# Indexer-query rotation: a second swap buffer and an earlier start for the first rotation and the weight splits

A Trainium2 kernel in raw Bass, reviewed for correctness before it was run.

## The reference

~~~python
import jax, jax.numpy as jnp
from jax import lax
import numpy as np
D_MODEL = 1024
BATCH = 1
SEQ = 1024
DEPTH = 2
DEC_BATCH = 8
DEC_SEQ = 8
PAST_LEN = 1024
PAGE_SIZE = 128
N_MIXERS = 2
N_A_LAYERS = (DEPTH + 1) // 2
N_B_LAYERS = DEPTH // 2
P_DIM = 256
EPS = 1e-6
ROPE_THETA = 10000.0
CHUNK = 128
A_WIDTH = 2 * D_MODEL
A_GROUPS = 8
A_GROUP_DIM = A_WIDTH // A_GROUPS
N_HEADS = 8
HEAD_DIM = D_MODEL // N_HEADS
N_KV_HEADS = 2
B_WIDTH = N_HEADS * HEAD_DIM
KV_WIDTH = N_KV_HEADS * HEAD_DIM
IDX_HEADS = 8
IDX_DIM = 64
TOPK_MAX = 256
Q_BLOCK = 128
B_SPLITS = (B_WIDTH, KV_WIDTH, KV_WIDTH, IDX_HEADS * IDX_DIM, IDX_DIM, IDX_HEADS, B_WIDTH)
B_IN = sum(B_SPLITS)
kernel_name = 'hybrid_gmlp_dsa_decode_step'
def rmsnorm(x, g):
    xf = x.astype(jnp.float32)
    r = lax.rsqrt(jnp.mean(xf * xf, axis=-1, keepdims=True) + EPS)
    return (xf * r).astype(x.dtype) * g
def rope(x, pos):
    half = x.shape[-1] // 2
    inv = ROPE_THETA ** (-jnp.arange(half, dtype=jnp.float32) / half)
    ang = pos.astype(jnp.float32)[:, None] * inv[None, :]
    cos = jnp.cos(ang)[:, None, :]
    sin = jnp.sin(ang)[:, None, :]
    x1, x2 = x[..., :half], x[..., half:]
    return jnp.concatenate([x1 * cos - x2 * sin, x2 * cos + x1 * sin], axis=-1).astype(x.dtype)
def mixer_a(h, w_in, w_s, b_s, g_v, w_out):
    bsz, t, _ = h.shape
    u, v, z = jnp.split(h @ w_in, 3, axis=-1)
    v = rmsnorm(v, g_v)
    c = min(t, CHUNK)
    n_chunks = t // c
    causal = jnp.tril(jnp.ones((c, c), dtype=bool))
    ws = jnp.where(causal[None], w_s[:, :c, :c], jnp.zeros((), w_s.dtype))
    vc = v.reshape(bsz, n_chunks, c, A_GROUPS, A_GROUP_DIM)
    mixed = jnp.einsum('gts,bnsgd->bntgd', ws, vc) + b_s[:, :c].T[None, None, :, :, None]
    y = u * mixed.reshape(bsz, t, A_WIDTH) * jax.nn.silu(z)
    return y @ w_out, v
def project_b(h, pos, w_in, g_q, g_k, g_ik):
    bsz, t, _ = h.shape
    pts = np.cumsum(B_SPLITS)[:-1].tolist()
    q, k, v, iq, ik, iw, z = jnp.split(h @ w_in, pts, axis=-1)
    q = rope(rmsnorm(q.reshape(bsz, t, N_HEADS, HEAD_DIM), g_q), pos)
    k = rope(rmsnorm(k.reshape(bsz, t, N_KV_HEADS, HEAD_DIM), g_k), pos)
    v = v.reshape(bsz, t, N_KV_HEADS, HEAD_DIM)
    iq = rope(iq.reshape(bsz, t, IDX_HEADS, IDX_DIM), pos)
    ik = rope(rmsnorm(ik, g_ik)[:, :, None, :], pos)[:, :, 0, :]
    return q, k, v, iq, ik, iw, z
def indexer_scores(iq, iw, ik):
    s = jax.nn.relu(jnp.einsum('bthd,bsd->bths', iq, ik).astype(jnp.float32))
    return jnp.einsum('bths,bth->bts', s, iw.astype(jnp.float32)) * (IDX_DIM ** -0.5 * IDX_HEADS ** -0.5)
def attend_selected(q, k_sel, v_sel, valid):
    bsz, t, h, d = q.shape
    qg = q.reshape(bsz, t, N_KV_HEADS, h // N_KV_HEADS, d)
    s = jnp.einsum('btgrd,btkgd->btgrk', qg, k_sel).astype(jnp.float32) * (d ** -0.5)
    s = jnp.where(valid[:, :, None, None, :], s, -jnp.inf)
    p = jax.nn.softmax(s, axis=-1).astype(v_sel.dtype)
    o = jnp.einsum('btgrk,btkgd->btgrd', p, v_sel)
    return o.reshape(bsz, t, h * d)
def dsa_prompt(q, k, v, iq, ik, iw):
    bsz, s = q.shape[:2]
    topk = min(TOPK_MAX, s // 4)
    n_blocks = s // Q_BLOCK
    key_pos = jnp.arange(s)
    bi = jnp.arange(bsz)[:, None, None]
    def block(i):
        start = i * Q_BLOCK
        qb = lax.dynamic_slice_in_dim(q, start, Q_BLOCK, axis=1)
        iqb = lax.dynamic_slice_in_dim(iq, start, Q_BLOCK, axis=1)
        iwb = lax.dynamic_slice_in_dim(iw, start, Q_BLOCK, axis=1)
        qpos = start + jnp.arange(Q_BLOCK)
        sc = indexer_scores(iqb, iwb, ik)
        adm = key_pos[None, :] <= qpos[:, None]
        sc = jnp.where(adm[None], sc, -jnp.inf)
        _, idx = lax.top_k(sc, topk)
        valid = idx <= qpos[None, :, None]
        return attend_selected(qb, k[bi, idx], v[bi, idx], valid)
    out = lax.map(block, jnp.arange(n_blocks))
    return out.transpose(1, 0, 2, 3).reshape(bsz, s, B_WIDTH)
def dsa_sample(q, k_new, v_new, iq, ik_new, iw, cache_k, cache_v, cache_ik, page_table, layer):
    db, t = q.shape[:2]
    n_pages = page_table.shape[1]
    past = n_pages * PAGE_SIZE
    L = past + t
    topk = min(TOPK_MAX, L // 4)
    ik_past = cache_ik[page_table, layer].reshape(db, past, IDX_DIM)
    ik_all = jnp.concatenate([ik_past, ik_new], axis=1)
    sc = indexer_scores(iq, iw, ik_all)
    qpos = past + jnp.arange(t)
    adm = jnp.arange(L)[None, :] <= qpos[:, None]
    sc = jnp.where(adm[None], sc, -jnp.inf)
    _, idx = lax.top_k(sc, topk)
    valid = idx <= qpos[None, :, None]
    from_past = idx < past
    pidx = jnp.minimum(idx, past - 1)
    phys = jnp.take_along_axis(page_table, (pidx // PAGE_SIZE).reshape(db, t * topk), axis=1).reshape(db, t, topk)
    slot = pidx % PAGE_SIZE
    nidx = jnp.clip(idx - past, 0, t - 1)
    bi = jnp.arange(db)[:, None, None]
    sel = from_past[..., None, None]
    k_sel = jnp.where(sel, cache_k[phys, layer, slot], k_new[bi, nidx])
    v_sel = jnp.where(sel, cache_v[phys, layer, slot], v_new[bi, nidx])
    return attend_selected(q, k_sel, v_sel, valid)
def per_layer_embed(x, p, g, w_gate, w_pe):
    return x + jax.nn.sigmoid(rmsnorm(x, g) @ w_gate) * (p @ w_pe)
def setup_inputs(seed: int = 0) -> dict:
    key = jax.random.key(seed)
    ks = jax.random.split(key, 24)
    n_pages = PAST_LEN // PAGE_SIZE
    n_pool = (DEC_BATCH * n_pages * 5) // 4
    nrm = lambda k, shape, scale=1.0: jax.random.normal(k, shape, jnp.float32) * scale
    page_table = jax.random.permutation(ks[5], n_pool)[:DEC_BATCH * n_pages].reshape(DEC_BATCH, n_pages).astype(jnp.int32)
    return {
        'x_prompt': nrm(ks[0], (BATCH, SEQ, D_MODEL)),
        'x_sample': nrm(ks[1], (DEC_BATCH, DEC_SEQ, D_MODEL)),
        'cache_k': nrm(ks[2], (n_pool, N_B_LAYERS, PAGE_SIZE, N_KV_HEADS, HEAD_DIM)),
        'cache_v': nrm(ks[3], (n_pool, N_B_LAYERS, PAGE_SIZE, N_KV_HEADS, HEAD_DIM)),
        'cache_ik': nrm(ks[4], (n_pool, N_B_LAYERS, PAGE_SIZE, IDX_DIM)),
        'page_table': page_table,
        'p_prompt': nrm(ks[6], (DEPTH, BATCH, SEQ, P_DIM)),
        'p_sample': nrm(ks[7], (DEPTH, DEC_BATCH, DEC_SEQ, P_DIM)),
        'g_norm': 1.0 + nrm(ks[8], (DEPTH, D_MODEL), 0.05),
        'w_in_a': nrm(ks[9], (N_A_LAYERS, D_MODEL, 3 * A_WIDTH), D_MODEL ** -0.5),
        'w_s_a': nrm(ks[10], (N_A_LAYERS, A_GROUPS, CHUNK, CHUNK), CHUNK ** -0.5),
        'b_s_a': 1.0 + nrm(ks[11], (N_A_LAYERS, A_GROUPS, CHUNK), 0.1),
        'g_v_a': 1.0 + nrm(ks[12], (N_A_LAYERS, A_WIDTH), 0.05),
        'w_out_a': nrm(ks[13], (N_A_LAYERS, A_WIDTH, D_MODEL), A_WIDTH ** -0.5),
        'w_in_b': nrm(ks[14], (N_B_LAYERS, D_MODEL, B_IN), D_MODEL ** -0.5),
        'g_q_b': 1.0 + nrm(ks[15], (N_B_LAYERS, HEAD_DIM), 0.05),
        'g_k_b': 1.0 + nrm(ks[16], (N_B_LAYERS, HEAD_DIM), 0.05),
        'g_ik_b': 1.0 + nrm(ks[17], (N_B_LAYERS, IDX_DIM), 0.05),
        'w_out_b': nrm(ks[18], (N_B_LAYERS, B_WIDTH, D_MODEL), B_WIDTH ** -0.5),
        'g_pe': 1.0 + nrm(ks[19], (DEPTH, D_MODEL), 0.05),
        'w_pe_gate': nrm(ks[20], (DEPTH, D_MODEL, D_MODEL), D_MODEL ** -0.5),
        'w_pe_proj': nrm(ks[21], (DEPTH, P_DIM, D_MODEL), P_DIM ** -0.5),
    }
def reference(x_prompt, x_sample, cache_k, cache_v, cache_ik, page_table, p_prompt, p_sample,
              g_norm, w_in_a, w_s_a, b_s_a, g_v_a, w_out_a, w_in_b, g_q_b, g_k_b, g_ik_b, w_out_b,
              g_pe, w_pe_gate, w_pe_proj):
    yp, ys = x_prompt, x_sample
    past = page_table.shape[1] * PAGE_SIZE
    pos_p = jnp.arange(x_prompt.shape[1])
    pos_s = past + jnp.arange(x_sample.shape[1])
    kp_l, vp_l, ikp_l, ks_l, vs_l, iks_l, cv_l = [], [], [], [], [], [], []
    for i in range(DEPTH):
        j = i // N_MIXERS
        hp = rmsnorm(yp, g_norm[i])
        hs = rmsnorm(ys, g_norm[i])
        if i % N_MIXERS == 0:
            op, _ = mixer_a(hp, w_in_a[j], w_s_a[j], b_s_a[j], g_v_a[j], w_out_a[j])
            os_, v_rows = mixer_a(hs, w_in_a[j], w_s_a[j], b_s_a[j], g_v_a[j], w_out_a[j])
            cv_l.append(v_rows)
        else:
            q, k, v, iq, ik, iw, z = project_b(hp, pos_p, w_in_b[j], g_q_b[j], g_k_b[j], g_ik_b[j])
            op = (dsa_prompt(q, k, v, iq, ik, iw) * jax.nn.silu(z)) @ w_out_b[j]
            kp_l.append(k)
            vp_l.append(v)
            ikp_l.append(ik)
            q, k, v, iq, ik, iw, z = project_b(hs, pos_s, w_in_b[j], g_q_b[j], g_k_b[j], g_ik_b[j])
            att = dsa_sample(q, k, v, iq, ik, iw, cache_k, cache_v, cache_ik, page_table, j)
            os_ = (att * jax.nn.silu(z)) @ w_out_b[j]
            ks_l.append(k)
            vs_l.append(v)
            iks_l.append(ik)
        yp = per_layer_embed(yp + op, p_prompt[i], g_pe[i], w_pe_gate[i], w_pe_proj[i])
        ys = per_layer_embed(ys + os_, p_sample[i], g_pe[i], w_pe_gate[i], w_pe_proj[i])
    k_prompt = jnp.stack(kp_l, axis=1)
    v_prompt = jnp.stack(vp_l, axis=1)
    ik_prompt = jnp.stack(ikp_l, axis=1)
    k_sample = jnp.stack(ks_l, axis=1)
    v_sample = jnp.stack(vs_l, axis=1)
    ik_sample = jnp.stack(iks_l, axis=1)
    chunk_v_sample = jnp.stack(cv_l, axis=1)
    return (yp, ys, k_prompt, v_prompt, ik_prompt, k_sample, v_sample, ik_sample, chunk_v_sample)
_drawn_inputs = setup_inputs
def setup_inputs(seed=0):
    import zlib
    import numpy as np
    out = dict(_drawn_inputs(seed))
    spreads = {}
    factors = {'g_q_b': 8.0, 'g_pe': 5.063}
    for name, (base, spread) in spreads.items():
        noise = np.random.default_rng([zlib.crc32(name.encode()), seed]).standard_normal(out[name].shape)
        drawn = base * np.exp(spread * noise) if base else spread * noise
        out[name] = __import__('jax').numpy.asarray(drawn.astype(out[name].dtype))
    for name, factor in factors.items():
        out[name] = (out[name] * factor).astype(out[name].dtype)
    return out
~~~

## The kernel before

This version passed the check below.

Parts that the change does not touch are left out, as marked.

~~~python
from contextlib import ExitStack
import numpy as np
import concourse.bass as bass
from concourse import mybir
F32 = mybir.dt.float32
F32R = mybir.dt.float32r
BF16 = mybir.dt.bfloat16
I32 = mybir.dt.int32
U32 = mybir.dt.uint32
ALU = mybir.AluOpType
ACT = mybir.ActivationFunctionType
AX = mybir.AxisListType
P = 128
D = 1024
KD = D // P
SEQ, DEC_B, DEC_T = 1024, 8, 8
NS = DEC_B * DEC_T
NT = NS + SEQ
TP = NT + 4
NC3 = TP // 3
CHUNK = 128
NBLK = SEQ // CHUNK
AW = 2 * D
KA = AW // P
NGRP = 8
PD = 256
EPS = 1e-6
THETA = 10000.0
PAGE, NPAGE = 128, 8
PAST = PAGE * NPAGE
NH, DH, NKV, REP = 8, 128, 2, 4
IH, ID = 8, 64
TOPK = 256
SLS = PAST + NS
QOFF, KOFF, VOFF, IQOFF, IKOFF, ZOFF = 0, 1024, 1280, 1536, 2048, 2120
MASKED = -2.0e38
BIG = 1.0e30
BANK = 512
GROUPS = [(0, 576, 4, True, 2), (576, 512, 4, False, 1)]
GW = 576
U_A = [0, 64]
U_GATE = [128, 169]
U_IK, U_IQ, U_K, U_V, U_Q, U_Z, U_O = 136, 137, 141, 143, 145, 153, 161
N_UNITS = 177
# ... lines 45 to 48 left out
def rope_tables(half, heads):
    pos = np.concatenate([np.tile(PAST + np.arange(DEC_T), DEC_B), np.arange(SEQ), np.zeros(TP - NT)])
# ... lines 51 to 75 left out
def hybrid_trunk(nc, x_prompt, x_sample, cache_k, cache_v, cache_ik, page_table, p_prompt, p_sample,
# ... lines 77 to 81 left out
    with ctx:
        def sem(name):
            return ctx.enter_context(nc.semaphore(name))
# ... lines 85 to 90 left out
        def region(start, limit):
            pos = [start]
            def place(name, shape, dt=F32):
                size = int(np.prod(shape[1:])) * mybir.dt.size(dt)
                t = nc.alloc_sbuf_tensor_at(name, shape, dt, offset=pos[0])
                pos[0] += (size + 31) // 32 * 32
                assert pos[0] <= limit, (name, pos[0], limit)
# ... lines 98 to 115 left out
        rbc = fixed("rbc", [P, TP])
        fixed_ptab = nc.alloc_sbuf_tensor_at("ptab", [1, DEC_B * NPAGE], I32, offset=at[0])
        at[0] += 256
        X0 = at[0]
# ... lines 120 to 136 left out
        sqa = rbc
        yhi = nc.alloc_sbuf_tensor_at("yhi", [P, KA, 5 * P], F32R, offset=V0)
        vtmp = [szt, t1a]
        pl = region(Y0, Y0 + KA * GW * 4)
        xlate = pl("xlate", [P, 4, D])
        sqdump = pl("sqdump", [P, D], BF16)
        vdump = nc.alloc_sbuf_tensor_at("vdump", [P, KA, P], F32, offset=Y0)
        v_out = nc.alloc_sbuf_tensor_at("v_out", [NS, AW], F32, offset=Y0 + KA * P * 4)
        wsraw = pl("wsraw", [P, NGRP, P])
        gvb = pl("gvb", [NS, AW])
        xearly = nc.alloc_sbuf_tensor_at("xearly", [P, 5, D], F32, offset=V0)
        def xtile(j):
            return xearly[:, j] if j < 5 else xlate[:, j - 5]
        pl = region(D0, END)
        hhi = pl("hhi", [P, KD, TP], F32R)
        H1 = D0 + KD * TP * 4
        H2 = (END - KD * TP * 4) // 32 * 32
        hlo = nc.alloc_sbuf_tensor_at("hlo", [P, KD, TP], F32R, offset=H2)
        pl = region(H1, H2)
        pst = pl("pst", [P, 9, PD])
        xo = nc.alloc_sbuf_tensor_at("xo", [P, 2, TP], F32, offset=H1)
        pThi = pl("pThi", [P, 2, TP], F32R)
        pTlo = pl("pTlo", [P, 2, TP], F32R)
# ... lines 160 to 166 left out
        ystage = pl("ystage", [P, 2, 9, P])
        pl = region(H1, H2)
        qT = pl("qT", [P, NH, TP])
        sc = pl("sc", [P, block_off(NBLK)])
        scs = pl("scs", [NS, SLS])
        swp = pl("swp", [P, TP])
        tq = pl("tq", [P, TP])
        sqt = pl("sqt", [P, TP])
        caus = pl("caus", [P, 2 * P])
        iwt = pl("iwt", [P, 9, IH])
        qs = pl("qs", [P, 9, NH])
        nqs = pl("nqs", [P, 9, NH])
        repb = pl("repb", [NS, DEC_B, NS], BF16)
        tbit, cand, mbit = (pl(n, [P, 7], U32) for n in ("tbit", "cand", "mbit"))
        bitc = pl("bitc", [P, 7], U32)
        sgn, thr, cnt, need, kth, ge = (pl(n, [P, 7]) for n in ("sgn", "thr", "cnt", "need", "kth", "ge"))
        step = pl("step", [P, 3], I32)
        vdmp = acc[:].bitcast(BF16)[:, 0:TP]
        admp = acc[:].bitcast(BF16)[:, TP:2 * TP]
        pl = region(H1, H1 + NH * TP * 4)
        iqT = pl("iqT", [P, IH // 2, TP])
        csI, snI = pl("csI", [P, TP]), pl("snI", [P, TP])
        ikT = pl("ikT", [P, TP])
        iwT = nc.alloc_sbuf_tensor_at("iwT", [IH, TP], F32, offset=H1 + NH * TP * 4)
        pl = region(X0, X0 + KD * TP * 4)
        ikpg = [pl(f"ikpg{q}", [P, NPAGE // 2, 2, ID]) for q in range(DEC_B)]
        ikTb = [pl(f"ikTb{q}", [P, PAST // 2]) for q in range(2)]
        rels = pl("rels", [P, 2, PAST // 2])
        sbT = pl("sbT", [NS, DEC_B, NS])
        sbw = pl("sbw", [P, DEC_B, NS])
        iqb = pl("iqb", [P, DEC_B, NS])
        ikout = pl("ikout", [P, 9, ID])
        pl = region(X0, X0 + KD * TP * 4)
        csQ, snQ = pl("csQ", [P, TP]), pl("snQ", [P, TP])
        kT = pl("kT", [P, NKV, TP])
        vtok = pl("vtok", [P, 9, NKV * DH])
        qb = pl("qb", [P, DEC_B, NKV, NS])
        ROW = (TP * 4 + 31) // 32 * 32
        swp2, rbc2 = (nc.alloc_sbuf_tensor_at(n, [P, TP], F32, offset=H1 + q * ROW) for q, n in enumerate(("swp2", "rbc2")))
        kout = nc.alloc_sbuf_tensor_at("kout", [P, 9, NKV * DH], F32, offset=H1 + (IH // 2) * TP * 4)
        pl = region(D0, H1)
        PTs = pl("PTs", [P, NBLK, REP, P])
        kpg = [pl(f"kpg{q}", [P, NPAGE, NKV * DH]) for q in range(2)]
        kpg.append(nc.alloc_sbuf_tensor_at("kpg2", [P, NPAGE, NKV * DH], F32, offset=X0))
        rdiag = pl("rdiag", [P, REP, P])
        pl = region(H2, END)
        vpg = [pl(f"vpg{q}", [P, NPAGE, NKV * DH]) for q in range(2)]
        vpg = [[t[:, 0:NPAGE // 2], t[:, NPAGE // 2:]] for t in vpg]
        vpg.append([nc.alloc_sbuf_tensor_at(f"vpg2{q}", [P, NPAGE // 2, NKV * DH], F32, offset=W0 + q * 2 * KD * P * 4)[:]
                    for q in range(2)])
        kTb = pl("kTb", [P, NKV, PAST])
        Ps = pl("Ps", [P, SLS])
        PsT = pl("PsT", [P, 9, NS])
        amx, anb, asm, ars = (pl(n, [P, NBLK * NH]) for n in ("amx", "anb", "asm", "ars"))
        snb, ssm, srs, qcol, nqcol = (pl(n, [P, DEC_B]) for n in ("snb", "ssm", "srs", "qcol", "nqcol"))
        smx, ssn = (pl(n, [NS, 2, DEC_B]) for n in ("smx", "ssn"))
        d8 = pl("d8", [NS, DEC_T])
        bd8 = pl("bd8", [NS, DEC_B])
        qa8 = pl("qa8", [NS, NH, DEC_T])
        rsb = pl("rsb", [P, REP, P])
        heads, fold = rsb[:, 0], rsb[:, 1, 0:NS]
        pring = [swp, tq, sqt, rbc]
        NR = len(pring)
        hring = [sqt, rbc, swp, tq]
        zst = [swp, tq]
        zb = [nc.alloc_sbuf_tensor_at(f"zb{f}", [P, TP], F32,
                                      offset=(D0 if f < 3 else H1 + NH * TP * 4) + f % 3 * ROW)
              for f in range(6)] + [swp, tq]
        ptab = fixed_ptab
        PS = ctx.enter_context(nc.psum_tensor("PS", [P, 8, BANK], F32))
        PSF = PS[:].rearrange("p b n -> p (b n)")
        def slot3(s):
            return PS[:, 3 * s:3 * s + 3, 0:NC3]
        GB, EB, SB = 4, 1, (0, 3, 7)
        gate_ps, embed_ps = PS[:, GB:GB + 3, 0:NC3], PS[:, EB:EB + 3, 0:NC3]
        OUT_BANK = (7, 0, 7)
        def as3(ap):
            return ap.rearrange("p (b n) -> p b n", b=3)
        w_raw = [sem("w_raw0"), sem("w_raw1")]
# ... lines 246 to 267 left out
        G_ORDER = [(2, 3, 4, 5, 6, 0, 1, 7), tuple(range(KD))]
        xs_out, xs_in, tabI, tabQ, pt_in = (sem(n) for n in ("xs_out", "xs_in", "tabI", "tabQ", "pt_in"))
        BITS, EARLY_BITS, KV_BITS, Q_BITS = 31, 4, 1, 12
        JOINT = BITS - EARLY_BITS - KV_BITS
        SOLO = BITS - JOINT
        KV_TRIES = [("solo", t) for t in range(SOLO)] + [("pair", 0)]
        assert len(KV_TRIES) == SOLO + KV_BITS
        iq = {n: sem(f"iq_{n}") for n in ("swa", "t1d", "add")}
        qq = {n: sem(f"qq_{n}") for n in ("swa", "t1d", "add", "st", "end", "rt")}
        kk_ = {n: sem(f"k_{n}") for n in ("swa", "t1d", "sum", "rt", "done", "vev", "st")}
        tt_tr, tt_ev = sem("tt_tr"), sem("tt_ev")
        iw_tr, iw_ev = sem("iw_tr"), sem("iw_ev")
# ... lines 280 to 287 left out
        JOINT_THR, JOINT_CNT = EARLY_BITS + len(KV_TRIES), 2 * (EARLY_BITS + KV_BITS) + SOLO
        VBLK, ABLK = range(2, 6), range(6, NBLK)
# ... lines 290 to 300 left out
        xs = nc.dram_tensor("xs", [P, KD * TP], F32).ap()
        zs = nc.dram_tensor("zs", [KD, P, TP], F32).ap()
        tab = {n: nc.inline_tensor(a, name=n).ap() for n, a in
               zip(("tcI", "tsI", "tcQ", "tsQ"), rope_tables(ID // 2, 2) + rope_tables(DH // 2, 1))}
        STEPS = [(b, h) for b in range(NBLK) for h in range(NH)]
        NGR = NBLK * NKV
        SPREAD = {REP * (i + 1) + 1: i for i in range(NGR - 1)}
        PIECES, FIRST = [], []
        for n, (b, h) in enumerate(STEPS):
            if n in SPREAD:
                PIECES.append(None)
            FIRST.append(len(PIECES))
            PIECES += [(n, b, h, m) for m in range((b + 4) // 4)]
        SPREAD_AT = [FIRST[n] - 1 for n in SPREAD] + [len(PIECES)]
        LAST = [FIRST[n] + (b + 4) // 4 for n, (b, _) in enumerate(STEPS)]
        FRONT = ((2, 0), (3, 0))
        SCORES = ([(b, c, h) for b, c in FRONT for h in range(IH - 2)] +
                  [(b, c, h) for b, c in FRONT for h in range(IH - 2, IH)] +
                  [(b, c, h) for b in range(4, NBLK) for h in range(IH) for c in range((b + 4) // 4)])
        SCORED = {b: max(m for m, x in enumerate(SCORES) if x[0] == b) + 1 for b in range(2, NBLK)}
        RING = 4
# ... lines 322 to 329 left out
        def split_lo(pool, par, u):
            pool.wait_ge(w_hi, u + 1)
            nc.gpsimd.tensor_tensor(wlo[par][:], wraw[par][:], whi[par][:].bitcast(F32),
                                    ALU.subtract).then_inc(w_lo, 1)
        def gemm(pe, par, out, rhs_hi, rhs_lo, first=True, last=True, kwait=None, first_k=1, order=range(KD),
                 steps=range(KD)):
            for i in steps:
                k = order[i]
                if kwait is not None:
                    pe.wait_ge(kwait, first_k + i)
                for n, (w, r) in enumerate(((whi, rhs_hi), (whi, rhs_lo), (wlo, rhs_hi))):
# ... lines 341 to 424 left out
        ALL_COLS = [(NC3 * c, NC3) for c in range(3)]
        PIECES_P = [(kk, m, ((1, 2, 3), (0, 7, 3))[kk][m], NS * kk if m == 2 else 0, *(((NS, 512), (NS + 512, 512), (0, NS))[m]))
# ... lines 427 to 437 left out
        def _(sp):
# ... lines 439 to 483 left out
            sp.wait_ge(nB["sum"], nB.at("sum", 3))
            sp.dma_start(csI[:], tab["tcI"]).then_inc(tabI, 16)
            sp.dma_start(snI[:], tab["tsI"]).then_inc(tabI, 16)
            for f in range(1, 3):
                unit((U_IQ + f) % 2, U_IQ + f, slab(w_in_b[0], 0, IQOFF + f * P))
# ... lines 489 to 679 left out
        def _(act):
# ... lines 681 to 798 left out
            def store_tile(f):
                act.wait_ge(y_ev, 3 * f + 4)
                act.dma_start(y_sample.rearrange("b t d -> (b t) d")[:, f * P:(f + 1) * P],
                              ystage[0:NS, f % 2, 0, :]).then_inc(y_st[f % 2], 16)
                act.dma_start(y_prompt[0, :, f * P:(f + 1) * P].rearrange("(j p) d -> p j d", p=P),
                              ystage[:, f % 2, 1:9, :]).then_inc(y_st[f % 2], 16)
            gate_act(0, False)
            norm_roots(act, nB, ALL_COLS)
            split_unit(U_IK + 1)
            for k in range(KD):
                norm_hi(act, nB, k, lambda k: hhi[:, k, :], lambda k: hfb[:, k % 2, :])
            def swap(dst, slot, size, scale, n=P):
                for p0 in range(0, n, 2 * size):
                    for a, b in ((p0, p0 + size), (p0 + size, p0)):
                        last = nc.scalar.activation(as3(dst[a:a + size, :]), slot3(slot)[b:b + size], ACT.Copy,
                                                    scale=1.0 if scale is None else scale[b:b + size])
                return last
            split_unit(U_IQ + 1)
            act.wait_ge(w_used, U_IK + 1)
            nc.scalar.activation(as3(sqt[0:ID, :]), slot3(0)[0:ID], ACT.Square).then_inc(kk_["swa"], 1)
            for q in range(2):
                nc.scalar.activation(as3(ikT[ID * q:ID * q + ID, :]), slot3(0)[0:ID], ACT.Copy, scale=gqk[0:ID, 2:3])
                for a, b in ((0, ID // 2), (ID // 2, 0)):
                    nc.scalar.activation(as3(swp[ID * q + a:ID * q + a + ID // 2, :]), slot3(0)[b:b + ID // 2],
                                         ACT.Copy, scale=gqk[b:b + ID // 2, 2:3])
            nc.scalar.activation(as3(iwT[:]), slot3(0)[ID:ID + IH], ACT.Copy).then_inc(kk_["swa"], 1)
            def roots(n, dim, root=rbc):
                for c, (a, m) in enumerate(ALL_COLS):
                    act.wait_ge(kk_["sum"], 3 * n + c + 1)
                    nc.scalar.activation(root[:, a:a + m], PS[:, 6 + c % 2, 0:m], ACT.Sqrt, bias=eps[:],
                                         scale=1.0 / dim).then_inc(kk_["rt"], 1)
            roots(0, ID)
            for f in range(IH // 2):
                act.wait_ge(w_used, U_IQ + f + 1)
                act.wait_ge(iq["add"], f + 1)
                act.wait_ge(iq["t1d"], f + 3)
                swap(swp, (U_IQ + f) % 2, ID // 2, None).then_inc(iq["swa"], 1)
                if f < IH // 2 - 1:
                    split_unit(U_IQ + f + 2)
            act.wait_ge(kk_["done"], 1)
            def score_relu(m):
                b, c, h = SCORES[m]
                n = min(BANK, (b + 1) * P - c * BANK)
                act.wait_ge(sc_mm, m + 1)
                if m >= RING:
                    act.wait_ge(sc_ad, m - RING + 1)
                else:
                    act.wait_ge(iq["add"], 5 if m >= 2 else 4)
                nc.scalar.activation(pring[(m + 2) % RING][:, 0:n], PS[:, (m + 3) % 8, 0:n], ACT.Relu).then_inc(sc_re, 1)
            def pair_counts(thr_n, cnt_n):
                act.wait_ge(bit_thr, thr_n + 1)
                for j, b in enumerate(ABLK):
                    act.wait_ge(bit_cnt, cnt_n + j)
                    nc.scalar.activation(admp[:, 0:(b + 1) * P], area(b), ACT.Sign, bias=thr[:, b - 2:b - 1],
                                         scale=-1.0, accum_out=cnt[:, b - 2:b - 1]).then_inc(bit_cnt, 1)
            def sample_count():
                nc.scalar.activation(admp[0:NS, 0:SLS], scs[:], ACT.Sign, bias=thr[0:NS, 6:7], scale=-1.0,
                                     accum_out=cnt[0:NS, 6:7]).then_inc(bit_cnt, 1)
            def joint_counts(t):
                pair_counts(JOINT_THR + t, JOINT_CNT + 3 * t)
                act.wait_ge(bit_cnt, JOINT_CNT + 3 * t + 2)
                sample_count()
            def early_counts(t):
                pair_counts(t, 2 * t)
            def kv_counts(kind, t):
                thr_n, cnt_n = tried(kind, t)
                if kind == "pair":
                    pair_counts(thr_n, cnt_n)
                else:
                    act.wait_ge(bit_thr, thr_n + 1)
                    act.wait_ge(bit_cnt, cnt_n)
                    sample_count()
            def ikT_evac(b):
# ... lines 872 to 887 left out
            EARLY_AT = {1: 0, 3: 1, 5: 2, 7: 3}
# ... lines 889 to 910 left out
            def value_heads(g):
# ... lines 912 to 914 left out
                else:
                    act.wait_ge(kk_["sum"], 9)
                nc.scalar.activation(as3(sqt[:]), slot3((U_V + g) % 2), ACT.Copy).then_inc(kk_["vev"], 1)
                split_unit(U_V + g + 2)
            act.wait_ge(w_used, U_K + 1)
            act.wait_ge(sc_ad, len(SCORES))
            nc.scalar.activation(as3(sqt[:]), slot3(U_K % 2), ACT.Square).then_inc(kk_["swa"], 1)
            split_unit(U_V)
            act.wait_ge(kk_["t1d"], 1)
            swap(swp, U_K % 2, DH // 2, gqk[:, 1:2]).then_inc(kk_["swa"], 1)
            kv_counts("solo", 0)
            roots(1, DH)
            act.wait_ge(w_used, U_K + 2)
            act.wait_ge(kk_["sum"], 6)
            nc.scalar.activation(as3(sqt[:]), slot3((U_K + 1) % 2), ACT.Square).then_inc(kk_["swa"], 1)
            swap(swp2, (U_K + 1) % 2, DH // 2, gqk[:, 1:2]).then_inc(kk_["swa"], 1)
            split_unit(U_V + 1)
            kv_counts("solo", 1)
# ... lines 933 to 942 left out
            with act.Fori(0, NH // 2) as i:
                for ff in range(2):
                    f = 2 * i + ff
                    act.wait_ge(w_used, U_Q + f + 1)
                    act.wait_ge(qq["add"], f + 1)
                    act.wait_ge(qq["t1d"], f + 3)
                    act.wait_ge(qq["st"], f + 1)
                    slot = (U_Q + ff) % 2
                    nc.scalar.activation(as3(sqt[:]), slot3(slot), ACT.Square)
                    swap(swp, slot, DH // 2, gqk[:, 0:1]).then_inc(qq["swa"], 1)
                    split_hi(act, slot, (U_Q + ff) // 2 + i + 2, U_Q + f + 2)
                    for t in range(1 + ff):
                        joint_counts(3 * i + ff + t)
            act.wait_ge(qq["add"], 9)
            for f in range(KD):
                act.wait_ge(w_used, U_Z + f + 1)
                if f >= 2:
                    act.wait_ge(z_st[f % 2], 16 * (f // 2))
                nc.scalar.activation(as3(zst[f % 2][:]), slot3((U_Z + f) % 2), ACT.Silu).then_inc(z_ev, 1)
                if f + 1 < KD:
                    split_unit(U_Z + f + 2)
# ... lines 964 to 1036 left out
        def _(dve):
# ... lines 1038 to 1071 left out
            for g in range(2):
# ... lines 1073 to 1112 left out
                with dve.Fori(0, KA // 2) as i:
                    own.enter(i, 4)
                    for ff in range(2):
                        f = 2 * i + ff
                        for c in range(nch + has_s):
                            rows = P if c < nch else NS
                            scaled = nc.vector.tensor_scalar(
                                vs[0:rows, c * P:(c + 1) * P],
                                v_raw[0:rows, bass.ds(f, 1), c * P:(c + 1) * P].rearrange("p o n -> p (o n)"),
                                rv[0:rows, c:c + 1], None, ALU.mult)
                        scaled.then_inc(s["vs"], 1)
                        dve.wait_ge(w_used, U_A[g] + KA + 2 * f + 2)
# ... lines 1125 to 1163 left out
            def gate_dve(layer, last):
# ... lines 1165 to 1172 left out
                def tile(i, ff):
                    f = 2 * i + ff
                    dve.wait_ge(w_used, base + f + 1)
                    dve.wait_ge(s["sig"], s.at("sig", f + 1))
                    nc.vector.tensor_tensor(as3(tg), gate_ps, as3(rbc[:]), ALU.mult).then_inc(s["tg"], 1)
                    dve.wait_ge(s["pe"], s.at("pe", f + 2))
                    dve.wait_ge(s["sig"], s.at("sig", f + 2))
                    dve.wait_ge(s["xup"], s.at("xup", f + 1))
                    nc.vector.tensor_tensor(as3(tpe[:]), embed_ps, as3(sig[:]), ALU.mult).then_inc(s["t"], 1)
                    dve.wait_ge(s["t"], s.at("t", f + 2))
                    if last:
# ... lines 1184 to 1199 left out
                    dve.wait_ge(y_st[f % 2], 32 * (f // 2))
                for m in range(3):
                    dve.wait_ge(y_tr, 3 * f + m + 1)
                    if m < 2:
                        nc.vector.tensor_copy(ystage[:, f % 2, 1 + 4 * m:5 + 4 * m, :],
                                              PS[:, OUT_BANK[m], :].rearrange("p (j d) -> p j d", d=P)).then_inc(y_ev, 1)
                    else:
                        nc.vector.tensor_copy(ystage[0:NS, f % 2, 0, :], PS[0:NS, OUT_BANK[m], 0:P]).then_inc(y_ev, 1)
            gate_dve(0, False)
            norm_dve(dve, own, nB, ALL_COLS, lambda k: gn[:, 1, k:k + 1],
                     lambda k: hfb[:, k % 2, :], lambda k: hhi[:, k, :], lambda k: hlo[:, k, :], rbc[:].unsqueeze(1))
            def rotate(s, used, f, slot, dst, cs, sn, g):
                rotate_front(s, used, f, slot, cs, g)
                rotate_back(s, f, dst, sn)
            def rotate_front(s, used, f, slot, cs, g):
                dve.wait_ge(w_used, used + 1)
                dve.wait_ge(s["add"], f + 1)
                if g is None:
                    t = nc.vector.tensor_tensor(as3(tq[:]), slot3(slot), as3(cs[:]), ALU.mult)
                else:
                    t = nc.vector.scalar_tensor_tensor(as3(tq[:]), slot3(slot), g, as3(cs[:]), ALU.mult, ALU.mult)
                t.then_inc(s["t1d"], 1)
            def rotate_back(s, f, dst, sn):
                dve.wait_ge(s["swa"], f + 3)
                own.link(nc.vector.tensor_tensor(swp[:], swp[:], sn[:], ALU.mult))
                dve.wait_ge(s["t1d"], f + 3)
                nc.vector.tensor_tensor(dst, tq[:], swp[:], ALU.add).then_inc(s["add"], 1)
            dve.wait_ge(tabI, 32)
            dve.wait_ge(kk_["swa"], 2)
            own.link(nc.vector.tensor_tensor(ikT[:], ikT[:], csI[:], ALU.mult))
            own.link(nc.vector.tensor_tensor(swp[:], swp[:], snI[:], ALU.mult))
            own.link(nc.vector.tensor_tensor(ikT[:], ikT[:], swp[:], ALU.add))
            dve.sem_inc(iq["add"], 1)
            dve.wait_ge(kk_["rt"], 3)
            own.link(nc.vector.reciprocal(rbc[:], rbc[:]))
            nc.vector.tensor_tensor(ikT[:], ikT[:], rbc[:], ALU.mult).then_inc(kk_["done"], 1)
            def iq_rotate(f):
                rotate(iq, U_IQ + f, f, (U_IQ + f) % 2, iqT[:, f, :], csI, snI, None)
            def tokens_out(n, dst, width, off=0):
                for m in range(3):
                    dve.wait_ge(tt_tr, 3 * n + m + 1)
                    if m < 2:
                        nc.vector.tensor_copy(dst[:, 1 + 4 * m:5 + 4 * m, off:off + width],
                                              PS[:, 6 + m, 0:4 * width].rearrange("p (j d) -> p j d", d=width)).then_inc(tt_ev, 1)
                    else:
                        nc.vector.tensor_copy(dst[0:NS, 0, off:off + width], PS[0:NS, 6, 0:width]).then_inc(tt_ev, 1)
            iq_rotate(0)
            iq_rotate(1)
            dve.wait_ge(xs_out, 16)
            tokens_out(0, ikout, ID)
            idv = ident[0:NS, 0:NS].rearrange("p (b t) -> p b t", t=DEC_T).unsqueeze(2)
            nc.vector.tensor_copy(repb[:].rearrange("p b (h t) -> p b h t", t=DEC_T),
                                  idv.broadcast_to((NS, DEC_B, NH, DEC_T))).then_inc(ss_["pre"], 1)
            iq_rotate(2)
            dve.wait_ge(iw_tr, 1)
            c = (ID ** -0.5) * (IH ** -0.5)
            nc.vector.tensor_scalar(iwt[:, 1:9, :], PS[:, 7, IH:9 * IH].rearrange("p (j h) -> p j h", h=IH), c, None, ALU.mult)
            own.link(nc.vector.tensor_scalar(iwt[0:NS, 0, :], PS[0:NS, 7, 0:IH], c, None, ALU.mult))
            dve.sem_inc(iw_ev, 1)
            for q in range(2):
                last = nc.vector.tensor_tensor(
                    sbT[:, :, 32 * q:32 * q + 32].rearrange("p b (r t) -> p b r t", t=DEC_T),
                    idv.broadcast_to((NS, DEC_B, IH // 2, DEC_T)),
                    iwt[0:NS, 0, q:IH:2].unsqueeze(1).unsqueeze(3).broadcast_to((NS, DEC_B, IH // 2, DEC_T)), ALU.mult)
            last.then_inc(ss_["pre"], 1)
            iq_rotate(3)
            dve.wait_ge(ss_["pre"], 2)
            dve.wait_ge(iq["add"], 5)
            for p in range(2):
                for q in range(2):
                    last = nc.vector.tensor_copy(
                        iqb[ID * p:ID * p + ID, :, 32 * q:32 * q + 32].rearrange("p b (r t) -> p r b t", t=DEC_T),
                        iqT[ID * q:ID * q + ID, :, 0:NS].rearrange("p r (b t) -> p r b t", t=DEC_T))
            last.then_inc(ss_["pre"], 1)
            done = {}
            for m, (b, c, h) in enumerate(SCORES):
                n = min(BANK, (b + 1) * P - c * BANK)
                x = sc[:, block_off(b) + c * BANK:block_off(b) + c * BANK + n]
                dve.wait_ge(sc_re, m + 1)
                if h == 0:
                    nc.vector.tensor_scalar(x, pring[(m + 2) % RING][:, 0:n], iwt[:, 1 + b, h:h + 1], None,
                                            ALU.mult).then_inc(sc_ad, 1)
                else:
# ... lines 1283 to 1286 left out
            PROMPT = (P, slice(0, NBLK - 2), [sc[:, block_off(b):block_off(b + 1)] for b in range(2, NBLK)])
            SAMPLE = (NS, slice(NBLK - 2, NBLK - 1), [scs[:]])
            def count(group, op, against):
                rows, cols, areas = group
                for j, x in enumerate(areas, cols.start):
                    own.link(nc.vector.tensor_scalar(vdmp[0:rows, 0:x.shape[1]], x,
                                                     0.0 if against is None else against[0:rows, j:j + 1], None,
                                                     op, ALU.add, accum_out=cnt[0:rows, j:j + 1]))
            def start_search(group):
                r, c = slice(0, group[0]), group[1]
                count(group, ALU.is_ge, None)
                own.link(nc.vector.tensor_scalar(sgn[r, c], cnt[r, c], TOPK - 0.5, None, ALU.is_ge))
                own.link(nc.vector.tensor_scalar(tbit[r, c], sgn[r, c], -1.0, 1.0, ALU.mult, ALU.add))
                own.link(nc.vector.tensor_scalar(tbit[r, c], tbit[r, c], 31, 31, ALU.logical_shift_left, ALU.arith_shift_right))
                own.link(nc.vector.tensor_scalar(tbit[r, c], tbit[r, c], 0x7FFFFFFF, None, ALU.bitwise_and))
                own.link(nc.vector.tensor_scalar(sgn[r, c], sgn[r, c], 2.0, -1.0, ALU.mult, ALU.add))
                own.link(nc.vector.memset(bitc[r, c], 1 << 30))
# ... lines 1304 to 1306 left out
            def keep_bit(r, c):
                own.link(nc.vector.tensor_tensor(ge[r, c], cnt[r, c], kth[r, c], ALU.is_le))
                own.link(nc.vector.tensor_tensor(mbit[r, c], ge[r, c], bitc[r, c], ALU.mult))
                own.link(nc.vector.tensor_tensor(tbit[r, c], tbit[r, c], mbit[r, c], ALU.bitwise_xor))
                own.link(nc.vector.tensor_scalar(bitc[r, c], bitc[r, c], 1, None, ALU.logical_shift_right))
            ALL7, SCOL = (slice(0, P), slice(0, NBLK - 1)), (slice(0, NS), slice(NBLK - 2, NBLK - 1))
            SIX = (slice(0, P), slice(0, NBLK - 2))
            def block_counts():
                for b in VBLK:
                    own.link(nc.vector.tensor_scalar(vdmp[:, 0:(b + 1) * P], area(b), thr[:, b - 2:b - 1], None,
                                                     ALU.is_lt, ALU.add, accum_out=cnt[:, b - 2:b - 1]))
            def joint_try():
# ... lines 1319 to 1329 left out
            JOINT_LINKS = 5 + len(VBLK)
# ... lines 1331 to 1345 left out
            def above(part):
# ... lines 1347 to 1355 left out
                elif part <= 3:
                    j, x = ([(b - 2, area(b)) for b in ABLK] + [(NBLK - 2, scs[:])])[part - 1]
                    r = slice(0, x.shape[0])
                    own.link(nc.vector.tensor_scalar(vdmp[r, 0:x.shape[1]], x, thr[r, j:j + 1], None,
                                                     ALU.is_ge, ALU.add, accum_out=cnt[r, j:j + 1]))
                else:
                    own.link(nc.vector.scalar_tensor_tensor(step[:], cnt[:, a], TOPK - 0.5, sgn[:, a], ALU.is_ge, ALU.mult))
                    own.link(nc.vector.tensor_tensor(tbit[:, a].bitcast(I32), tbit[:, a].bitcast(I32), step[:], ALU.add))
            RESOLVE_AT = [(0, 1), (2, 3), (4,), (5,), (6,), (7,), (), ()]
# ... lines 1365 to 1395 left out
            def k_rotate(g):
                u = U_K + g
                dve.wait_ge(kk_["swa"], 3 + 3 * g)
                own.link(nc.vector.scalar_tensor_tensor(as3(tq[:]), slot3(u % 2), gqk[:, 1:2], as3(csQ[:]),
                                                        ALU.mult, ALU.mult))
                dve.sem_inc(kk_["t1d"], 1)
            def k_turn(g, half):
                dve.wait_ge(kk_["swa"], 4 + 2 * g)
                own.link(nc.vector.tensor_tensor(half[:], half[:], snQ[:], ALU.mult))
                own.link(nc.vector.tensor_tensor(tq[:], tq[:], half[:], ALU.add))
# ... lines 1406 to 1577 left out
            with dve.Fori(0, KD // 2) as i:
                for ff in range(2):
                    f = 2 * i + ff
                    dve.wait_ge(w_used, U_O + f + 1)
                    x = xT[:, bass.ds(f, 1), :].rearrange("p o (b n) -> p (o b) n", b=3)
                    nc.vector.tensor_tensor(x, slot3((U_O + ff) % 2), x, ALU.add).then_inc(oy["xup"], 1)
            gate_dve(1, True)
        @block.tensor
        def _(pe):
# ... lines 1587 to 1603 left out
            for g in range(2):
# ... lines 1605 to 1683 left out
                with pe.Fori(0, KD // 2) as i:
                    for ff in range(2):
                        pe.wait_ge(s["xup"], s.at("xup", 2 * i + ff + 1))
                        for half in range(2):
                            pe.wait_ge(w_lo, U_A[g] + 3 * KA + 4 * i + 2 * ff + half + 1)
                            gemm(pe, half, [(PS[:, 2 * ff + m, 0:h], c) for m, c in enumerate(halves)],
                                 lambda k, a, m: yhi[:, half * KD + k, a:a + m],
                                 lambda k, a, m: ylo[:, half * KD + k, a:a + m],
                                 first=half == 0, last=half == 1,
                                 kwait=None if ff else s["ylo"],
                                 first_k=s.at("ylo", half * KD + 2)).then_inc(w_used, 1)
            def gate_pe(layer, last):
# ... lines 1696 to 1769 left out
            THREE = [(m * NC3, NC3) for m in range(3)]
            def full_unit(u, par, kwait=None, first_k=1, within=()):
                pe.wait_ge(w_lo, u + 1)
                at, done = [k for k, _ in within] + [KD], 0
# ... lines 1774 to 1784 left out
            def head_sum(n, rows, c):
                a, m = ALL_COLS[c]
                if c == 0:
                    pe.wait_ge(kk_["swa"], 2 * n + 1)
                    if n == 1:
                        pe.wait_ge(tt_ev, 3)
# ... lines 1791 to 1820 left out
            INSIDE = [[(k, lambda c=c: head_sum(0, ID, c)) for k, c in ((3, 0), (4, 1), (6, 2))], [],
# ... lines 1822 to 1824 left out
            for f in range(IH // 2):
                pe.wait_ge(iq["swa"], f + 1)
                pe.wait_ge(iq["t1d"], f + 1)
                if f == 1:
                    pe.wait_ge(kk_["swa"], 2)
                full_unit(U_IQ + f, (U_IQ + f) % 2, within=INSIDE[f])
            pe.wait_ge(iq["add"], 4)
            for m, (b, c, h) in enumerate(SCORES):
                n = min(BANK, (b + 1) * P - c * BANK)
# ... lines 1834 to 1839 left out
                if m == 5:
                    pe.wait_ge(iq["swa"], 6)
                    pe.wait_ge(iq["t1d"], 6)
                if h == IH - 2:
                    pe.wait_ge(iq["add"], 5)
                nc.tensor.matmul(PS[:, (m + 3) % 8, 0:n], iqT[p0:p0 + ID, h // 2, c0:c0 + P],
                                 ikT[p0:p0 + ID, NS + c * BANK:NS + c * BANK + n], start=True,
# ... lines 1847 to 1898 left out
            PARTS = ((0, BANK), (BANK, BANK), (2 * BANK, NS))
# ... lines 1900 to 1910 left out
            full_unit(U_K + 1, (U_K + 1) % 2, within=inside((2, head_sum, 1, P, 0), (3, head_sum, 1, P, 1),
                                                            (5, head_sum, 1, P, 2)))
            pe.wait_ge(kk_["t1d"], 1)
            pe.wait_ge(kk_["swa"], 4)
            full_unit(U_V, U_V % 2, within=inside((1, head_sum, 2, P, 0), (2, head_sum, 2, P, 1), (4, head_sum, 2, P, 2),
                                                  (5, key_tokens, 0, 0), (6, key_tokens, 0, 1), (7, key_tokens, 0, 2)))
            pe.wait_ge(kk_["t1d"], 2)
            pe.wait_ge(kk_["swa"], 6)
            full_unit(U_V + 1, (U_V + 1) % 2, within=inside((2, value_tokens, 0, 0), (3, value_tokens, 0, 1),
                                                            (5, value_tokens, 0, 2), (6, key_tokens, 1, 0),
                                                            (7, key_tokens, 1, 1)))
            pe.wait_ge(kk_["vev"], 1)
            def q_unit(f, ff, within=()):
                pe.wait_ge(qq["swa"], f + 1)
                pe.wait_ge(qq["t1d"], f + 1)
                full_unit(U_Q + f, (U_Q + ff) % 2, within=within)
            def q_sums(f, part):
                if part == 0:
                    pe.wait_ge(qq["swa"], f + 3)
                for j in range(3 * part, 3 * part + 3):
                    c0, cn = tile_cols(j)
# ... lines 1932 to 1944 left out
            q_unit(NH - 1, 1, sums_inside(NH - 2))
            pe.wait_ge(qq["swa"], NH + 1)
            pe.wait_ge(qq["t1d"], NH + 1)
            full_unit(U_Z, U_Z % 2, within=sums_inside(NH - 1))
            pe.wait_ge(qq["st"], NH + 1)
            pe.sem_inc(qq["end"], 1)
            pe.wait_ge(qq["swa"], NH + 2)
            pe.wait_ge(qq["t1d"], NH + 2)
            full_unit(U_Z + 1, (U_Z + 1) % 2)
            with pe.Fori(1, KD // 2) as i:
# ... lines 1955 to 2086 left out
_INS = ['x_prompt', 'x_sample', 'cache_k', 'cache_v', 'cache_ik', 'page_table', 'p_prompt', 'p_sample', 'g_norm',
        'w_in_a', 'w_s_a', 'b_s_a', 'g_v_a', 'w_out_a', 'w_in_b', 'g_q_b', 'g_k_b', 'g_ik_b', 'w_out_b', 'g_pe',
        'w_pe_gate', 'w_pe_proj']
_OUTS = [(1, SEQ, D), (DEC_B, DEC_T, D), (1, 1, SEQ, NKV, DH), (1, 1, SEQ, NKV, DH), (1, 1, SEQ, ID),
         (DEC_B, 1, DEC_T, NKV, DH), (DEC_B, 1, DEC_T, NKV, DH), (DEC_B, 1, DEC_T, ID), (DEC_B, 1, DEC_T, AW)]
def kernel(**inputs):
# ... lines 2093 to 2096 left out
    for name in _INS:
        a = np.ascontiguousarray(inputs[name])
        arrays[f"in_{name}_dram"] = a
        args.append(nc.dram_tensor(f"in_{name}_dram", a.shape, mybir.dt.from_np(a.dtype), kind="ExternalInput").ap())
    for i, shape in enumerate(_OUTS):
        args.append(nc.dram_tensor(f"out_{i}_dram", shape, F32, kind="ExternalOutput").ap())
# ... lines 2103 to 2106 left out
~~~

## The change

The four indexer-query rotations shared one buffer `swp` for the half-swapped copy, so each ACT swap had to wait until DVE finished the previous rotation, and the first waited on the key's rotation. The change adds `swpI` and alternates the two through `iq_swap`, which relaxes ACT's wait to the rotation two back. DVE's rotation is split into `iq_first` and `iq_second`, so the first product is issued before the key's reciprocal. ACT also splits the next weight unit before each swap, so that PE gets its weights sooner.

~~~diff
--- before.py
+++ after.py
@@ -202,8 +202,10 @@
         vtok = pl("vtok", [P, 9, NKV * DH])
         qb = pl("qb", [P, DEC_B, NKV, NS])
         ROW = (TP * 4 + 31) // 32 * 32
         swp2, rbc2 = (nc.alloc_sbuf_tensor_at(n, [P, TP], F32, offset=H1 + q * ROW) for q, n in enumerate(("swp2", "rbc2")))
+        swpI = nc.alloc_sbuf_tensor_at("swpI", [P, TP], F32, offset=H1 + 7 * ROW)
+        iq_swap = [swpI, swp, swpI, swp]
         kout = nc.alloc_sbuf_tensor_at("kout", [P, 9, NKV * DH], F32, offset=H1 + (IH // 2) * TP * 4)
         pl = region(D0, H1)
         PTs = pl("PTs", [P, NBLK, REP, P])
         kpg = [pl(f"kpg{q}", [P, NPAGE, NKV * DH]) for q in range(2)]
@@ -828,14 +830,15 @@
                     nc.scalar.activation(root[:, a:a + m], PS[:, 6 + c % 2, 0:m], ACT.Sqrt, bias=eps[:],
                                          scale=1.0 / dim).then_inc(kk_["rt"], 1)
             roots(0, ID)
             for f in range(IH // 2):
-                act.wait_ge(w_used, U_IQ + f + 1)
-                act.wait_ge(iq["add"], f + 1)
-                act.wait_ge(iq["t1d"], f + 3)
-                swap(swp, (U_IQ + f) % 2, ID // 2, None).then_inc(iq["swa"], 1)
                 if f < IH // 2 - 1:
                     split_unit(U_IQ + f + 2)
+                act.wait_ge(w_used, U_IQ + f + 1)
+                if f:
+                    act.wait_ge(iq["add"], f)
+                act.wait_ge(iq["t1d"], f + 3)
+                swap(iq_swap[f], (U_IQ + f) % 2, ID // 2, None).then_inc(iq["swa"], 1)
             act.wait_ge(kk_["done"], 1)
             def score_relu(m):
                 b, c, h = SCORES[m]
                 n = min(BANK, (b + 1) * P - c * BANK)
@@ -1229,22 +1232,34 @@
             own.link(nc.vector.tensor_tensor(ikT[:], ikT[:], csI[:], ALU.mult))
             own.link(nc.vector.tensor_tensor(swp[:], swp[:], snI[:], ALU.mult))
             own.link(nc.vector.tensor_tensor(ikT[:], ikT[:], swp[:], ALU.add))
             dve.sem_inc(iq["add"], 1)
+            def iq_first(f):
+                dve.wait_ge(w_used, U_IQ + f + 1)
+                dve.wait_ge(iq["add"], f + 1)
+                nc.vector.tensor_tensor(as3(tq[:]), slot3((U_IQ + f) % 2), as3(csI[:]), ALU.mult).then_inc(iq["t1d"], 1)
+            def iq_second(f):
+                turned = iq_swap[f]
+                dve.wait_ge(iq["swa"], f + 3)
+                own.link(nc.vector.tensor_tensor(turned[:], turned[:], snI[:], ALU.mult))
+                dve.wait_ge(iq["t1d"], f + 3)
+                nc.vector.tensor_tensor(iqT[:, f, :], tq[:], turned[:], ALU.add).then_inc(iq["add"], 1)
+            def iq_rotate(f):
+                iq_first(f)
+                iq_second(f)
+            iq_first(0)
             dve.wait_ge(kk_["rt"], 3)
             own.link(nc.vector.reciprocal(rbc[:], rbc[:]))
             nc.vector.tensor_tensor(ikT[:], ikT[:], rbc[:], ALU.mult).then_inc(kk_["done"], 1)
-            def iq_rotate(f):
-                rotate(iq, U_IQ + f, f, (U_IQ + f) % 2, iqT[:, f, :], csI, snI, None)
             def tokens_out(n, dst, width, off=0):
                 for m in range(3):
                     dve.wait_ge(tt_tr, 3 * n + m + 1)
                     if m < 2:
                         nc.vector.tensor_copy(dst[:, 1 + 4 * m:5 + 4 * m, off:off + width],
                                               PS[:, 6 + m, 0:4 * width].rearrange("p (j d) -> p j d", d=width)).then_inc(tt_ev, 1)
                     else:
                         nc.vector.tensor_copy(dst[0:NS, 0, off:off + width], PS[0:NS, 6, 0:width]).then_inc(tt_ev, 1)
-            iq_rotate(0)
+            iq_second(0)
             iq_rotate(1)
             dve.wait_ge(xs_out, 16)
             tokens_out(0, ikout, ID)
             idv = ident[0:NS, 0:NS].rearrange("p (b t) -> p b t", t=DEC_T).unsqueeze(2)
~~~

## The check

The check is the build for the chip, then a run in the instruction-level simulator with its race detector on. The run must end, and the outputs must be finite and agree with the reference within bounds. The ways it can end:

A. it passes
B. a data race: two accesses to the same memory (SBUF, PSUM or DRAM) that nothing orders, a PSUM bank conflict among them
C. a semaphore race: a wait that different increments can meet, or an increment or clear that is not ordered with a wait and can change what the wait sees
D. deadlock or hang: instructions wait on each other for ever, whether the build finds the cycle, the simulator stops, or the run times out
E. NaN or inf turns up in an output or on the way
F. wrong values: finite, but they differ from the reference by more than the check allows
G. a read of memory that was never written or still holds another tile's data, or an access out of bounds
H. the build refuses the kernel: no space, an operand or instruction that the hardware rules do not allow, or a check of the builder such as low-precision accumulation
I. the chip stops the program with an error

## The review, before the run

**Semaphore counts.** `iq["swa"]` and `iq["t1d"]` must start at 2, since DVE waits for `f + 3` after the swap that makes the count `init + f + 1`. `iq["add"]` is 1 after the key and `f + 2` after rotation f.
- Swap 0 needs no `add` wait for a buffer of its own.
- Swap 1 writes `swp` after `add >= 1`, when the key has finished with `swp`.
- Swap 2 writes `swpI` after `add >= 2`, when rotation 0 is done.
- Swap 3 writes `swp` after `add >= 3`, when rotation 1 is done.

These counts are right. Totals are unchanged, so PE's `swa` and `t1d` waits of 6 and `score_relu`'s `add` waits of 4 and 5 still hold.

**PSUM slots.** ACT still waits for `t1d >= f + 3` before reading the slot DVE read, so the two engines do not read one bank together. PE reuses a slot only after both counts. Safe.

**`iq_first(0)` moved ahead of the reciprocal.** It writes `tq` after `add >= 1` and unit 0's `w_used`. The sums and roots for `kk_["rt"]` do not need DVE, so no cycle appears. `iq_second(0)` waits on `swa` and `t1d`. Safe.

**`split_unit` ahead of the swap.** Existing calls such as `split_unit(U_IQ + 1)` already precede the matching `w_used` wait, so it appears to guard itself. The load order on SP is not fully shown, which leaves a small deadlock risk.

**Placement of `swpI`.** This deserves the least trust. TP = 64 + 1024 + 4 = 1092, so a row is 4368 bytes and ROW is 4384. In the region at H1:
- `iqT` occupies 0 to 17472.
- `csI` starts at 17472, `snI` at 21856.
- `ikT` runs from 26240 to 30608.
- `swpI`, at `H1 + 7 * ROW`, runs from 30688 to 35056.
- `iwT` is at `H1 + NH * TP * 4`, which is 34944.

The start clears `ikT`, but the end runs 112 bytes into `iwT`. Columns 1064 to 1091 of `swpI` on partitions 0 to 7 are columns 0 to 27 of `iwT`, the indexer weights of the first 28 sample tokens. The region's limit is also 34944, so a `pl` allocation would have tripped its assert. `alloc_sbuf_tensor_at` bypasses that test. The tail also touches the start of `sc`, but `sc` is written later by DVE, so that part is harmless.

**Is `iwT` live then?** ACT writes it just before `roots(0, ID)`. PE transposes it later and signals `iw_tr`, which DVE awaits only after `iq_rotate(2)`. The visible part of `INSIDE` gives unit 0 to head sums and unit 1 nothing, so the transpose belongs to unit 2 or 3. PE enters unit 2 only after `swa >= 3`, that is after swap 0 has filled `swpI` on all partitions and columns. The weights are therefore already damaged when read. That alone would change the sample top-k choice and `ys`.

**Ordering.** Nothing on ACT waits for `iw_tr`. Swap 2 writes `swpI` after unit 2's `w_used`, `add >= 2` and `t1d >= 5`. Of the `iq` counts, PE's unit 3 waits only for `swa >= 4` and `t1d >= 4`. If the transpose of `iwT` sits in unit 3, as DVE's order (key tokens, rotation 2, then `iw_tr`) suggests, its read is unordered with ACT's swap 2. It is unordered too with DVE's `turned[:] * snI` of rotation 2. The detector should stop there before any output is compared.

If the transpose sits late in unit 2, bank 7's evacuation by `tokens_out` probably orders it after rotation 0, and the `w_used` wait orders swap 2 after it. The run would then end with wrong values. The hidden lines decide between these two.

**Shapes, dtypes and numerics.** `iq_swap` buffers are [P, TP] F32 like `swp`, and the arithmetic is unchanged. `swap` writes all 128 partitions before DVE reads, so there is no unwritten read.

Chances: A 2%, B 67%, C 1%, D 2%, E 1%, F 25%, G 1%, H 1%, I 0%.

Forecast: B

## The result

The version failed with a data race.

~~~text
RaceCondition: Single-core race (core 0)
READ(iwT_129) without proper synchronization with prior op WRITE(swpI_152) which is Activation instruction #343, but this READ is only synchronized with Activation instructions through #341.
Prior Instruction I-4326 : ACT Activation wait:S[iq_t1d]>=5 out=[dt.float32@swpI_152_set:[[1092, 32], [1, 1092]]] in=[dt.float32@PS_set+132608:[[4096, 32], [512, 3], [1, 364]], 0, 1, 0] func=ActivationFunctionType.Copy 
Current Instruction I-11359 :  PE Matmult wait:S[tt_ev]>=3 out=[dt.float32@PS_set+3584:[[4096, 64], [1, 8]]] in=[dt.float32@ident_49_set:[[128, 8], [1, 8]], dt.float32@iwT_129_set:[[1092, 8], [1, 64]]] start_tensor_calc=True stop_tensor_calc=True is_transpose=True tile_size=(32, 64) tile_position=(0, 0) 
~~~

## The repair

A later version passed the same check. Against the failing version:

~~~diff
--- before.py
+++ after.py
@@ -181,35 +181,35 @@
         bitc = pl("bitc", [P, 7], U32)
         sgn, thr, cnt, need, kth, ge = (pl(n, [P, 7]) for n in ("sgn", "thr", "cnt", "need", "kth", "ge"))
         step = pl("step", [P, 3], I32)
         vdmp = acc[:].bitcast(BF16)[:, 0:TP]
         admp = acc[:].bitcast(BF16)[:, TP:2 * TP]
         pl = region(H1, H1 + NH * TP * 4)
         iqT = pl("iqT", [P, IH // 2, TP])
         csI, snI = pl("csI", [P, TP]), pl("snI", [P, TP])
         ikT = pl("ikT", [P, TP])
-        iwT = nc.alloc_sbuf_tensor_at("iwT", [IH, TP], F32, offset=H1 + NH * TP * 4)
+        iwT = nc.alloc_sbuf_tensor_at("iwT", [IH, TP], F32, offset=H1 + NH * TP * 4 + 64)
         pl = region(X0, X0 + KD * TP * 4)
         ikpg = [pl(f"ikpg{q}", [P, NPAGE // 2, 2, ID]) for q in range(DEC_B)]
         ikTb = [pl(f"ikTb{q}", [P, PAST // 2]) for q in range(2)]
         rels = pl("rels", [P, 2, PAST // 2])
         sbT = pl("sbT", [NS, DEC_B, NS])
         sbw = pl("sbw", [P, DEC_B, NS])
         iqb = pl("iqb", [P, DEC_B, NS])
         ikout = pl("ikout", [P, 9, ID])
         pl = region(X0, X0 + KD * TP * 4)
         csQ, snQ = pl("csQ", [P, TP]), pl("snQ", [P, TP])
         kT = pl("kT", [P, NKV, TP])
         vtok = pl("vtok", [P, 9, NKV * DH])
         qb = pl("qb", [P, DEC_B, NKV, NS])
         ROW = (TP * 4 + 31) // 32 * 32
         swp2, rbc2 = (nc.alloc_sbuf_tensor_at(n, [P, TP], F32, offset=H1 + q * ROW) for q, n in enumerate(("swp2", "rbc2")))
-        swpI = nc.alloc_sbuf_tensor_at("swpI", [P, TP], F32, offset=H1 + 7 * ROW)
+        swpI = nc.alloc_sbuf_tensor_at("swpI", [P, TP], F32, offset=H1 + 4 * TP * 4 + 3 * ROW)
         iq_swap = [swpI, swp, swpI, swp]
         kout = nc.alloc_sbuf_tensor_at("kout", [P, 9, NKV * DH], F32, offset=H1 + (IH // 2) * TP * 4)
         pl = region(D0, H1)
         PTs = pl("PTs", [P, NBLK, REP, P])
         kpg = [pl(f"kpg{q}", [P, NPAGE, NKV * DH]) for q in range(2)]
         kpg.append(nc.alloc_sbuf_tensor_at("kpg2", [P, NPAGE, NKV * DH], F32, offset=X0))
         rdiag = pl("rdiag", [P, REP, P])
         pl = region(H2, END)
         vpg = [pl(f"vpg{q}", [P, NPAGE, NKV * DH]) for q in range(2)]
~~~

## Which parts matter

Each of these was run through the same check:

- only the part of the repair at lines 190 to 190 (from `iwT = nc.alloc_sbuf_tensor_at("iwT", [IH, TP], F32, offset=H1 + NH * T`) of the failing version: failed with a data race, as before
- only the part of the repair at lines 206 to 206 (from `swpI = nc.alloc_sbuf_tensor_at("swpI", [P, TP], F32, offset=H1 + 7 * R`) of the failing version: failed with a data race, as before

## Why

**The fault.** Two buffers share bytes:

`swpI = nc.alloc_sbuf_tensor_at("swpI", [P, TP], F32, offset=H1 + 7 * ROW)`

`iwT = nc.alloc_sbuf_tensor_at("iwT", [IH, TP], F32, offset=H1 + NH * TP * 4)`

A row is TP * 4 = 4368 bytes, and ROW rounds it up to 4384. Offsets from H1:

| Buffer | Start | End |
|---|---|---|
| `iqT` | 0 | 17472 |
| `csI` | 17472 | 21840 |
| `snI` | 21856 | 26224 |
| `ikT` | 26240 | 30608 |
| `swpI` | 30688 | 35056 |
| `iwT` | 34944 | 39312 |

`swpI` runs 112 bytes into `iwT`. Columns 1064 to 1091 of `swpI` on partitions 0 to 7 are columns 0 to 27 of `iwT`, the indexer weights of sample tokens. A `pl` allocation after `ikT` would have reached 35008 and met the region's limit of 34944, but `alloc_sbuf_tensor_at` bypasses that assert.

**The message.** The prior instruction waits for `iq_t1d` >= 5. ACT's wait is `f + 3`, so f = 2. It writes partitions 0 to 31 from PSUM partition 32, bank 3 (132608 = 32 * 4096 + 1536), which is the first activation of `swap(iq_swap[f], ...)` on slot 1. The current instruction is PE's transpose of columns 0 to 63 of `iwT` into bank 7.

The code limits where that read can stand. Had it come before the `w_used` increment of unit 2, ACT's `act.wait_ge(w_used, U_IQ + f + 1)` would have ordered swap 2 after it. Had it come after `pe.wait_ge(iq["add"], 4)`, rotation 2 would have ordered it after swap 2. So it lies between, while PE works on unit 3, where the printed waits are `swa >= 4`, `t1d >= 4` and the `w_lo` wait of `full_unit`, whose weight split ACT issues before swap 1. The wait on `tt_ev` >= 3 adds the end of `tokens_out(0, ikout, ID)`, which follows rotation 1. None of these covers swap 2. This fits "only synchronized with Activation instructions through #341", against a write numbered #343.

**An ordered overwrite as well.** ACT writes `iwT` before `roots(0, ID)`, and swap 0 follows in ACT's program order. It fills `swpI` before PE's read, which is ordered after it. The weights are already lost by then, so a wait between swap 2 and the transpose would at best silence the detector and leave the weights wrong (not run).

**The repair.** It changes two lines, and both are needed.
- `swpI` moves down 64 bytes to `H1 + 4 * TP * 4 + 3 * ROW` = 30624, directly after the slot of `ikT`, and ends at 34992.
- `iwT` moves up 64 bytes to 35008, which leaves a gap of 16 bytes.

The part runs agree. With only `iwT` moved, `swpI` still ends at 35056, 48 bytes past 35008. With only `swpI` moved, it ends at 34992, 48 bytes past 34944. Each leaves 12 shared columns, and each failed with a data race.

Moving `swpI` alone could not have been enough anywhere between the end of `ikT` and the start of `iwT`: 34944 - 30608 is 4336 bytes, and a row needs 4368. The repair separates the buffers, so it removes the conflict itself, and the repaired version passed. The wait counts, the earlier `split_unit` and the split rotation are unchanged by it, so none of them needed mending.

**Not settled.** The line holding the transpose is left out, and its place follows from the waits. No run shows how far the lost weights would have moved the outputs.

## On a chip

Yes: swap 0 overwrites the first 28 columns of `iwT` before PE reads them, in an order the code enforces, so the indexer weights of the first 28 sample tokens would be wrong whatever the timing; this rests on the code. The unordered write of swap 2 adds a real hazard, since "Trainium Architecture — The Big Picture" in the Trainium skill says engines run in parallel and unsynchronised access to the same memory is a real hazard.

## The review in hindsight

The review forecast B and named the buffers and the instruction pair that the tool reported. The deciding step was to lay out byte offsets for the whole region: "`swpI`, at `H1 + 7 * ROW`, runs from 30688 to 35056", set against `iwT` at 34944. It then asked "Is `iwT` live then?" and compared swap 2's waits (`add >= 2`, `t1d >= 5`) with PE's waits for unit 3 (`swa >= 4`, `t1d >= 4`), which is the pair in the message.

It also saw that swap 0 had already damaged the weights, so F was a fair second choice. The choice between B and F hung on the place of the transpose, which is in lines left out.

One step was right but weaker than the code allows, which made no difference: bank 7's evacuation "probably orders it after rotation 0", while the printed DVE code places `tokens_out(0, ikout, ID)` after `iq_rotate(1)`, which is a stronger order.

## What to carry to other kernels

When a change adds a buffer at a hand-computed offset, write out start and end bytes for every neighbour that is live at that time, using each allocator's own rounding: here `7 * ROW` rounded seven rows, while `iqT` packed four without rounding. Check the end as well as the start, because an absolute placement bypasses the region's limit test. When two buffers overlap, look for ordered overwrites too, since a wait that quiets the race detector does not restore lost data. Check that one move frees enough bytes: here each move alone left 48 shared bytes and still raced.
